# A change to a kernel

A Trainium2 kernel in raw Bass. Each change is traced through the code before it is run; then its result is given, and at the end why.

## The inputs

From the reference program:

~~~python
D_MODEL = 1024
BATCH = 1
SEQ = 512
DEPTH = 2
DEC_BATCH = 1
DEC_SEQ = 32
PAST_LEN = 256
CHUNK = 64
Q_BLOCK = 128
EPS = 1e-6
POOL_GROUPS = 4
POOL_GROUP_DIM = 64
POOL_WIDTH = POOL_GROUPS * POOL_GROUP_DIM
POOL_WINDOWS = (2, 4, 8, 16)
POOL_HIST = 15
MLA_HEADS = 8
MLA_Q_LORA = 256
MLA_KV_LORA = 128
MLA_NOPE = 64
MLA_ROPE = 32
MLA_V = 64
MLA_QK = MLA_NOPE + MLA_ROPE
ROPE_THETA = 10000.0
SB_HEADS = 4
SB_HEAD_DIM = 64
SB_WIDTH = SB_HEADS * SB_HEAD_DIM
N_BRANCH = 3
IN_SPLITS = (POOL_WIDTH, MLA_Q_LORA, MLA_KV_LORA, MLA_ROPE, SB_WIDTH, SB_WIDTH, SB_WIDTH, N_BRANCH * D_MODEL)
IN_COLS = POOL_WIDTH + MLA_Q_LORA + MLA_KV_LORA + MLA_ROPE + 3 * SB_WIDTH + N_BRANCH * D_MODEL
N_GROUPS = 4
EXPERTS_PER_GROUP = 4
N_EXPERTS = N_GROUPS * EXPERTS_PER_GROUP
TOP_K = 2
D_EXPERT = 256
kernel_name = "hybrid_streaming_encoder_step"
~~~

The reference program's inputs, by name, type and shape:

~~~text
x_prompt: float32 [1, 512, 1024]
x_sample: float32 [1, 32, 1024]
cache_mla_latent: float32 [2, 1, 256, 128]
cache_mla_krope: float32 [2, 1, 256, 32]
cache_sb_k: float32 [2, 1, 256, 4, 64]
cache_sb_v: float32 [2, 1, 256, 4, 64]
state_pool: float32 [2, 1, 15, 256]
g_mix_norm: float32 [2, 1024]
w_in: float32 [2, 1024, 4512]
w_pool_lin: float32 [2, 4, 64, 64]
pool_scale: float32 [2, 256]
g_q_lora: float32 [2, 256]
w_uq: float32 [2, 256, 768]
g_kv_lora: float32 [2, 128]
w_ukv: float32 [2, 128, 1024]
g_qk_q: float32 [2, 96]
g_qk_k: float32 [2, 96]
w_br_pool: float32 [2, 256, 1024]
w_br_mla: float32 [2, 512, 1024]
w_br_sb: float32 [2, 256, 1024]
w_out: float32 [2, 1024, 1024]
g_ffn_norm: float32 [2, 1024]
w_router_group: float32 [2, 1024, 4]
b_router_group: float32 [2, 4]
w_router_expert: float32 [2, 1024, 16]
b_router_expert: float32 [2, 16]
w_exp_gate: float32 [2, 16, 1024, 256]
w_exp_up: float32 [2, 16, 1024, 256]
w_exp_down: float32 [2, 16, 256, 1024]
~~~

## The kernel

This version passes the check below. Parts that the changes do not touch are left out, as marked.

~~~python
from contextlib import ExitStack
import numpy as np
import concourse.bass as bass
from concourse import mybir
F32 = mybir.dt.float32
F32R = mybir.dt.float32r
BF16 = mybir.dt.bfloat16
FP16 = mybir.dt.float16
I32 = mybir.dt.int32
U32 = mybir.dt.uint32
ALU = mybir.AluOpType
ACT = mybir.ActivationFunctionType
# ... lines 13 to 15 left out
P = 128
D = 1024
DC = D // P
SEQ, DEC, PAST = 512, 32, 256
T = SEQ + DEC
# ... lines 21 to 24 left out
TO = [0, 128, 256, 384, 512]
NTILE = len(TM)
KM = TM + [128, 128]
KO = TO + [544, 672]
NKT = len(KM)
KEYS = SEQ + DEC + PAST
# ... lines 31 to 34 left out
C_QS, C_KS, C_VS, C_GATE = 672, 928, 1184, 1440
HEADS, NOPE, VD, QK = 8, 64, 64, 96
SBH = 4
HR = ROPE // 2
NE, NG, EPG, DE = 16, 4, 4, 256
# ... lines 40 to 48 left out
UW = 16 + SEQ + 16 + DEC
UP, US = 16, 16 + SEQ + 16
SB_BLOCKS = [(0, 0, 0, 512), (512, 1, 128, 384), (896, 3, 384, 128), (1024, 2, 256, 256)]
SB_SAMPLE = [(1280, 5), (1312, 6), (1344, 4)]
SBC = 1376
NEG = -1e30
MLA_ORDER = [3, 2, 1, 0, 4]
CONST_COLS = [("ID", P), ("NTRI", P), ("STRI", P), ("COS", 80), ("SIN", 80), ("INVC", 32), ("JL", 20), ("VALID", 20), ("STEP", 5), ("TILE", 8), ("E128", 16), ("IOTA", P), ("TOK", 5)]
# ... lines 57 to 63 stand in the diff
def hybrid_streaming_encoder(nc, A, out):
    ctx = ExitStack()
    with ctx:
        def sb(name, shape, dt=F32):
            return ctx.enter_context(nc.sbuf_tensor(name, shape, dt))
        def dram(name, shape, dt=F32):
            return nc.dram_tensor(name, shape, dt, kind="Internal").ap()
        def sem(name, per=0, start=0):
            return (ctx.enter_context(nc.semaphore(name)), per, start)
        con = sb("con", [P, NCONST])
        lat = sb("lat", [P, NKT, KV_LORA])
        krt = sb("krt", [P, NKT, ROPE])
        small = sb("small", [P, 160])
        sums = sb("sums", [P, NTILE, HEADS])
        nmax = sb("nmax", [P, 3])
        kss = sb("kss", [P, 2, HEADS])
        gk_bc = sb("gk_bc", [P, KV_LORA])
        bias_bc = sb("bias_bc", [P, 20])
        hist = sb("hist", [16, POOL_W])
        wpl = sb("wpl", [P, 2, P])
        wrt = sb("wrt", [P, DC, 20])
        pool_out = sb("pool_out", [16, 4 * P])
        ones_b = sb("ones_b", [P, P], BF16)
# ... lines 87 to 95 stand in the diff
        slots = sb("slots", [P, 2 * NTILE], I32)
        shapes = {
            "x_ybr": [P, DC, T],
            "xn": [P, DC, T],
            "qt_ht": [P, DC, T],
# ... lines 101 to 103 left out
            "qs": [P, 2, T],
            "kst": [P, 3 * T],
            "cqT": [P, 2, T],
            "lT": [P, KEYS],
            "vv": [P, NKT, HEADS * VD],
            "work": [P, 6896],
        }
        with ExitStack() as plain:
            (x_ybr, xn, qt_ht, big, ksv, wr, qs, kst_, cqT, lT, vv, work) = (
                plain.enter_context(nc.sbuf_tensor(name, shape, F32)) for name, shape in shapes.items())
        def overlay(shapes, suffix="", dt=F32):
            with ExitStack() as plain:
                return {name: plain.enter_context(nc.sbuf_tensor(name + suffix, shape, dt)) for name, shape in shapes.items()}
# ... lines 117 to 134 left out
        enter_shapes = {"pad_a": [P, 31504], "w_one": [P, 2048], "pad_b": [P, 1760], "rows_lo": [P, DC, T]}
        enter_r = overlay(enter_shapes, "_r", F32R)
        x_r, xn_r, qt_r, big_r, ksv_r, wr_r, qs_r, kst_r, cqT_r, lT_r, vv_r, work_r = (
            sb(f"{name}_r", shape, F32R) for name, shape in shapes.items())
        ybr = x_ybr
        qT = qt_ht
        kst = kst_[:, 0:2 * KEYS].rearrange("p (m n) -> p m n", m=2)
# ... lines 142 to 145 left out
        sb_ = big[:, o + 4 * UW:o + 6 * UW].rearrange("p (m n) -> p m n", m=2)
        yp = work[:, 4200:4200 + 2 * T].rearrange("p (m n) -> p m n", m=2)
        kT = big[:, 0:8 * KEYS].rearrange("p (h n) -> p h n", h=HEADS)
        sq = work[:, 0:2 * 768].rearrange("p (s n) -> p s n", s=2)
        rope_t = work[:, 6144:6144 + 512].rearrange("p (a n) -> p a n", a=4)
# ... lines 151 to 156 stand in the diff
        ot = work[:, 2560:3072]
        sg = work[:, 0:2 * T].rearrange("p (s n) -> p s n", s=2)
        acc = work[:, 2 * T:3 * T]
        tmp = work[:, 3 * T:4 * T]
        hsum = work[:, 4 * T:5 * T]
        xn_lo, ybr_lo = xn_r, x_r
        xn_hi = ([lT_r[:, 0:T], kst_r[:, 2 * T:3 * T], qs_r[:, 0, :], qs_r[:, 1, :]]
                 + [big_r[:, (8 + i) * T:(9 + i) * T] for i in range(4)])
        vv_rows = vv_r[:, :, :].rearrange("p t n -> p (t n)")
        ybr_hi = ([cqT_r[:, 0, :], cqT_r[:, 1, :]] + [vv_rows[:, i * T:i * T + T] for i in range(4)]
                  + [kst_r[:, i * T:i * T + T] for i in range(2)])
        hT_hi = qt_r
        hT_lo = big_r[:, 0:DC * T].rearrange("p (k n) -> p k n", k=DC)
        rows_hi, rows_lo = qt_r, enter_r["rows_lo"]
        w_one = enter_r["w_one"]
        pw_hi = [work_r[:, 0:2048], w_one[:, 0:1280], work_r[:, 2048:4096], work_r[:, 4096:6144], work_r[:, 0:2048], work_r[:, 2048:4096]]
        wsp = [ksv_r[:, :, :].rearrange("p t n -> p (t n)")[:, 0:3072], work_r[:, 3072:6144]]
        gate_hi, gate_lo = ([w[:, o:o + 1024].rearrange("p (k n) -> p k n", k=DC) for w in wsp] for o in (0, 1024))
        brw_hi, brw_lo = ([w[:, o:o + 512].rearrange("p (k n) -> p k n", k=4) for w in wsp] for o in (2048, 2560))
        SPLITS = ([(ybr[:, k, :], ybr_hi[k], ybr_lo[:, k, :]) for k in (0, 1)] + [(xn[:, 0, :], xn_hi[0], xn_lo[:, 0, :])]
# ... lines 177 to 204 left out
        ident = con[:, K_ID:K_ID + P]
        ntri = con[:, K_NTRI:K_NTRI + P]
# ... lines 207 to 217 left out
        ps = ctx.enter_context(nc.psum_tensor("ps", [P, 8, 512], F32))
# ... lines 219 to 296 left out
        kq_rs = sem("kq_rs", 12)
        kq_n = sem("kq_n", 12)
        kq_tp = sem("kq_tp", 12)
        kq_ev = sem("kq_ev", 12)
# ... lines 301 to 310 stand in the diff
        s_mm = sem("s_mm", NU)
        s_max = sem("s_max", NU)
        s_exp = sem("s_exp", NU)
        pt_mm = sem("pt_mm", NU)
# ... lines 315 to 389 left out
        def stand(eng):
            eng.sem_inc(passed[eng.engine][0], 1)
# ... lines 392 to 396 left out
        def f32(ap):
            return ap.bitcast(F32)
# ... lines 399 to 404 left out
        def load_gate_up(l, e, i):
            for m, nm in enumerate(("w_exp_gate", "w_exp_up")):
                src = A[nm].rearrange("l e r c -> (l e) r c")[bass.ds(l * NE + e, 1)]
                nc.sync.dma_start(gu_w[i][:, m], src.rearrange("o (p k) n -> p (o k) n", p=P)).then_inc(gu_in[i][0], 16)
        def load_down(l, e, i):
            src = A["w_exp_down"].rearrange("l e r c -> (l e) r c")[bass.ds(l * NE + e, 1)]
            nc.sync.dma_start(down_w[i], src.rearrange("o (p k) n -> p (o k) n", p=P)).then_inc(dn_in[i][0], 16)
# ... lines 412 to 416 left out
        def _(sp):
            starts(sp, outs)
            def first_cols(l, c):
                lo, n = ((C_Q, 256), (C_KV, 160), (C_KS, 256), (C_VS, 256))[c]
                w = wr[:, c, 0:8 * n].rearrange("p (k n) -> p k n", k=DC)
                src = row(A["w_in"], l)[:, :, lo:lo + n].rearrange("o (k p) n -> p (o k) n", p=P)
                for k in (0, 4):
                    sp.dma_start(w[:, k:k + 4], src[:, k:k + 4]).then_inc(w_in_[c][0], 16)
# ... lines 425 to 427 left out
            def small_loads(l):
                def layer(name):
                    return row(A[name], l)
                with nc.allow_non_contiguous_dma(reason="gains are a few hundred elements"):
                    n_small = 0
                    def load(dst, src):
                        nonlocal n_small
                        n_small += 1
                        sp.dma_start(dst, src).then_inc(smalls[0], 16)
# ... lines 437 to 456 left out
            for l in range(DEPTH):
# ... lines 458 to 460 left out
                def chunk(c, base, pieces, extra=None):
# ... lines 462 to 465 left out
                    for dst, src in pieces:
                        sp.dma_start(dst, src).then_inc(w_in_[s][0], 16)
                def cols(c, name, lo, n):
                    s = c % RING
                    w = wr[:, s, 0:8 * n].rearrange("p (k n) -> p k n", k=DC)
                    src = mat(name)[:, :, lo:lo + n].rearrange("o (k p) n -> p (o k) n", p=P)
                    chunk(c, 0, [(w[:, 0:4], src[:, 0:4]), (w[:, 4:8], src[:, 4:8])])
                if l == 0:
# ... lines 474 to 476 left out
                    sp.wait_ge(dve_fills[0], DVE_FILLS)
# ... lines 478 to 488 left out
                sp.dma_start(row(out["lat_s"], l).rearrange("o b p n -> p (o b n)"), lat[0:DEC, 4, :]).then_inc(outs[0], 16)
                sp.wait_ge(kr_n[0], at(kr_n, l, 1))
                sp.dma_start(row(out["kr_p"], l).rearrange("o b (t p) n -> p (o b t) n", p=P), krt[:, 0:4, :]).then_inc(outs[0], 16)
                sp.dma_start(row(out["kr_s"], l).rearrange("o b p n -> p (o b n)"), krt[0:DEC, 4, :]).then_inc(outs[0], 16)
                sp.wait_ge(tk_ev[0], at(tk_ev, l, 20))
                for nm, c in (("sbk", 0), ("sbv", 256)):
                    sp.dma_start(row(out[nm + "_p"], l).rearrange("o b (t p) h n -> p (o b t) (h n)", p=P),
                                 ksv[:, 0:4, c:c + 256]).then_inc(outs[0], 16)
                    sp.dma_start(row(out[nm + "_s"], l).rearrange("o b p h n -> p (o b h n)"),
                                 ksv[0:DEC, 4, c:c + 256]).then_inc(outs[0], 16)
# ... lines 499 to 502 left out
                with sp.Fori(0, 4) as dp:
                    for b, (nm, k0, k1) in enumerate((("w_br_pool", 0, 2), ("w_br_mla", 2, 6), ("w_br_sb", 6, 8))):
# ... lines 505 to 509 left out
                        src = mat("w_in")[:, :, bass.ds(dp * 256 + (C_GATE + D * b), 256)].rearrange("o (k p) n -> p (o k) n", p=P)
                        sp.dma_start(w[:, 0:4], src[:, 0:4]).then_inc(w_in_[b][0], 16)
                        sp.dma_start(w[:, 4:8], src[:, 4:8]).then_inc(w_in_[b][0], 16)
# ... lines 513 to 561 left out
                if l + 1 < DEPTH:
# ... lines 563 to 568 left out
                    stand(sp)
# ... lines 570 to 572 left out
                with sp.If(pairs > 0):
                    with sp.Fori(0, SPARE // 2) as it:
                        n = spare(it)
                        for s, i in enumerate(SPARE_SLOTS):
                            e = sp.value_load(ints[0:1, bass.ds(it * 2 + s, 1)], min_val=0, max_val=NE - 1)
                            sp.wait_ge(dn_mm[0], at(dn_mm, l, n + (s - 1)))
                            stand(sp)
# ... lines 580 to 583 left out
            for t in range(NTILE):
# ... lines 585 to 587 left out
                else:
                    sp.dma_start(out["y_s"].rearrange("b p n -> p (b n)"), xres[t][0:DEC, :]).then_inc(y_out[0], 16)
# ... lines 590 to 592 left out
        def _(pool):
            for l in range(DEPTH):
                pool.wait_ge(pr_low[0], at(pr_low, l, NTILE))
                stand(pool)
                for k in range(DC):
                    nc.gpsimd.tensor_tensor(xn[:, k, :], f32(rows_hi[:, k, :]), f32(rows_lo[:, k, :]), ALU.add).then_inc(xn_rdy[0], 1)
                if l == 0:
# ... lines 600 to 619 stand in the diff
                        pool.wait_ge(xg_tr[0], at(xg_tr, l, e - 1))
                    stand(pool)
                    pool.indirect_dma_start(xg[:, e % 2, :], None, xrow_d,
                                            bass.IndirectOffsetOnAxis(ap=row_of[:, e:e + 1], axis=0)).then_inc(xg_in[e % 2][0], 16)
# ... lines 624 to 627 left out
                with pool.If(pairs > 0):
                    with pool.Fori(0, SPARE // 2) as it:
                        n = spare(it)
                        for s in range(2):
                            pool.wait_ge(idx_ev[0], at(idx_ev, l, n + (s + 1)))
                            pool.wait_ge(xg_tr[0], at(xg_tr, l, n + (s - 1)))
                            stand(pool)
# ... lines 635 to 640 left out
                stand(pool)
# ... lines 642 to 647 left out
        def _(pe):
            mm = nc.tensor.matmul
# ... lines 650 to 653 left out
            def busy(b, n):
                for _ in range(n):
                    mm(bank(b), ident, con[:, 0:512], start=True, stop=True, skip_group_check=True)
            pe.wait_ge(dve_fills[0], DVE_FILLS)
            for l in range(DEPTH):
# ... lines 659 to 745 left out
                for m in range(2):
                    ins = nc.tensor.transpose(bank(7, P, 16, P * m), u[:, m, UP + SEQ - 16:UP + SEQ], ident)
                    ins = nc.tensor.transpose(bank(7, P, 16, 256 + P * m), u[:, m, US + DEC - 16:US + DEC], ident)
                ins.then_inc(h_tr[0], 1)
                pe.wait_ge(tp_ev[0], at(tp_ev, l, 10))
                for m in range(2):
                    for h in range(2):
                        ins = mm(bank(2 * m + h, HALF), wpl[:, m, :], yp[:, m, h * HALF:(h + 1) * HALF], start=True, stop=True)
# ... lines 754 to 756 left out
                def kq_products(n):
# ... lines 758 to 760 left out
                    if n < 7:
# ... lines 762 to 764 left out
                        for h in range(2):
                            ins = mm(bank(b + h, 512, m), lT[:, KO[t]:KO[t] + m], wr[:, 2, 512 * h:512 * h + 512], start=True, stop=True)
                    else:
# ... lines 768 to 770 left out
                        for h in range(2):
                            for k in range(2):
                                ins = mm(bank(b + h, 384, m), cqT[:, k, TO[t]:TO[t] + m],
                                         wr[:, 3, 768 * k + 384 * h:768 * k + 384 * h + 384], start=(k == 0), stop=(k == 1))
                    ins.then_inc(kq_mm[0], 1)
                zf = ps[:, :, :].rearrange("p b n -> p (b n)")
                def zcol(h, lo, n, m=P):
                    return zf[0:m, 1536 * (h % 2) + lo:1536 * (h % 2) + lo + n]
                def z_products(h):
# ... lines 780 to 791 stand in the diff
                for n in range(12):
                    if n < 10:
                        kq_products(n + 2)
                    m = KM[n] if n < 7 else TM[n - 7]
                    if n == 11:
                        pe.wait_ge(kq_raw[0], at(kq_raw, l, 12))
                        z_products(0)
                    if n >= 2:
                        pe.wait_ge(kq_ev[0], at(kq_ev, l, n - 1))
                    if n == 10:
                        busy(4, 2)
                    pe.wait_ge(kq_n[0], at(kq_n, l, n + 1))
                    if m < P:
                        stand(pe)
                    for h in range(HEADS):
# ... lines 807 to 831 stand in the diff
                        pe.wait_ge(sv_ev[0], at(sv_ev, l, 2))
                    v = 256 + 64 * h
                    for i, (lo, kt_, q0, nq) in enumerate(SB_BLOCKS):
                        mm(ps[pb:pb + 64, 6, q0:q0 + nq], ksv[:, kt_, v:v + 64], a_[:, lo:lo + nq],
                           start=(i == 0), stop=(i == 3), skip_group_check=True)
                    for i, (lo, kt_) in enumerate(SB_SAMPLE):
                        m = KM[kt_]
                        ins = mm(ps[pb:pb + 64, 7, 0:DEC], ksv[0:m, kt_, v:v + 64], a_[0:m, lo:lo + DEC],
                                 start=(i == 0), stop=(i == 2), skip_group_check=True)
                    ins.then_inc(sv_mm[0], 1)
# ... lines 842 to 860 stand in the diff
                    t, h = MLA_ORDER[n // HEADS], n % HEADS
                    if n >= 3:
                        pe.wait_ge(s_exp[0], at(s_exp, l, n - 2))
                    m = TM[t]
                    q = qT[0:QK, h, TO[t]:TO[t] + m]
                    if t < 4:
                        nk = P * (t + 1)
                        mm(bank(n % 3, nk), q, kT[0:QK, h, 0:nk], start=True, stop=False, skip_group_check=True)
                        ins = mm(bank(n % 3, 64, P, nk - 64), halfrow[:, :], negrow[:, :], start=False, stop=True, skip_group_check=True)
                    else:
                        ins = mm(bank(n % 3, 288, m), q, kT[0:QK, h, SEQ:KEYS], start=True, stop=True)
                    ins.then_inc(s_mm[0], 1)
                def turn(n):
# ... lines 874 to 877 left out
                    if t == 4:
                        stand(pe)
                    if t < 4:
                        for j in range(t + 1):
                            ins = nc.tensor.transpose(bank(3 + n % 2, P, P, P * j), pr[:, n % 3, P * j:P * j + P], ident)
                    else:
                        for j, lo in ((1, 32), (2, 160)):
                            nc.tensor.transpose(bank(3 + n % 2, DEC, P, DEC * j), pr[0:DEC, n % 3, lo:lo + P], ident[0:DEC, 0:DEC])
                        ins = nc.tensor.transpose(bank(3 + n % 2, DEC, DEC, 0), pr[0:DEC, n % 3, 0:DEC], ident[0:DEC, 0:DEC])
# ... lines 887 to 999 left out
                pe.wait_ge(dve_fills[0], DVE_FILLS + 2)
# ... lines 1001 to 1095 left out
        def _(act):
# ... lines 1097 to 1101 left out
            act.dma_start(xres[4][0:DEC, :], A["x_sample"].rearrange("b p n -> p (b n)")).then_inc(rows_in[4][0], 16)
            act.wait_ge(dve_fills[0], DVE_FILLS)
# ... lines 1104 to 1107 left out
            for l in range(DEPTH):
                def rms(t, src, junk, ss, r_, x_s, sq_s, ln_s, rs_s):
                    m = TM[t]
                    act.wait_ge(x_s[0], at(x_s, l, t + 1))
                    f(junk[0:m, :], src[0:m, :], ACT.Square, accum_out=ss[0:m, t:t + 1]).then_inc(sq_s[0], 1)
# ... lines 1113 to 1115 left out
                    f(r_[0:m, t:t + 1], r_[0:m, t:t + 1], ACT.Exp, scale=-0.5).then_inc(rs_s[0], 1)
# ... lines 1117 to 1127 left out
                def projected(g, t, c):
# ... lines 1129 to 1135 left out
                    src = ps[r0:r0 + m, g % 6, 0:n]
                    if c < 2:
                        w = (Q_LORA, KV_LORA)[c]
                        f(dst[:, 0:w], src[:, 0:w], ACT.Square, accum_out=lss[0:m, 5 * c + t:5 * c + t + 1]).then_inc(lss_rdy[0], 1)
                        act.wait_ge(lss_rdy[0], at(lss_rdy, l, g + 1))
                    f(dst, src, ACT.Copy).then_inc(tk_ev[0], 1)
# ... lines 1142 to 1169 left out
                f(lrs[:, :], lrs[:, :], ACT.Exp, scale=-0.5).then_inc(lrs_rdy[0], 1)
# ... lines 1171 to 1179 left out
                for m in range(2):
# ... lines 1181 to 1183 left out
                    f(u[:, m, UP + HALF:UP + SEQ], ps[:, b + 1, 0:SEQ - HALF], ACT.Copy).then_inc(u_ev[0], 1)
                    f(u[:, m, US:US + DEC], ps[:, b + 1, SEQ - HALF:HALF], ACT.Copy).then_inc(u_ev[0], 1)
                for m in range(2):
                    act.wait_ge(cm_mm[0], at(cm_mm, l, m + 3))
                    f(halves(qs[:, m, :]), banks(4 + 2 * m), ACT.Copy, scale=0.125).then_inc(qs_ev[0], 1)
# ... lines 1189 to 1204 left out
                def kq_rstd(n):
# ... lines 1206 to 1209 left out
                    f(kss[0:m, n % 2], kss[0:m, n % 2], ACT.Exp, scale=-0.5).then_inc(kq_rs[0], 1)
                def kq_evac(n):
                    act.wait_ge(kq_tp[0], at(kq_tp, l, n + 1))
                    if n < 7:
                        dst, m, gain = kT[0:QK, :, KO[n]:KO[n] + KM[n]], KM[n], gains[0:QK, G_K:G_K + 1]
# ... lines 1215 to 1220 left out
                for n in range(12):
# ... lines 1222 to 1224 left out
                    if n >= 3:
                        act.wait_ge(kq_tp[0], at(kq_tp, l, n - 2))
# ... lines 1227 to 1237 left out
                kq_rstd(11)
                kq_evac(10)
                zf = ps[:, :, :].rearrange("p b n -> p (b n)")
                def softplus_tail(h):
# ... lines 1242 to 1247 stand in the diff
                    f(zs, zs, ACT.Exp, scale=-1.0).then_inc(z_act[0], 1)
                    act.wait_ge(z_act[0], at(z_act, l, 3 * h + 2))
                    f(zs, zs, ACT.Ln, bias=1.0).then_inc(z_act[0], 1)
                def high(j):
                    src, dst, _ = SPLITS[j]
                    f(dst, src, ACT.Copy).then_inc(sp_hi[0], 1)
                def gate_high(s, slot, lo):
                    src = wr[:, slot, :].rearrange("p (k n) -> p k n", k=DC)[:, :, lo:lo + P]
                    f(gate_hi[s], src, ACT.Copy).then_inc(g_hi[0], 1)
# ... lines 1257 to 1260 left out
                act.wait_ge(pl_ev[0], at(pl_ev, l, 2))
                for j in range(3):
                    high(j)
                for h in range(SBH):
                    act.wait_ge(sfx_mm[0], at(sfx_mm, l, h + 1))
                    if h >= 2:
                        act.wait_ge(sv_mm[0], at(sv_mm, l, h - 1))
                    f(aa[:, h % 2], zf[:, 1536 * (h % 2):1536 * (h % 2) + SBC], ACT.Exp).then_inc(a_raw[0], 1)
                    if h + 2 < SBH:
                        softplus_tail(h + 2)
                    if h % 2:
                        act.wait_ge(sv_mm[0], at(sv_mm, l, h + 1))
                        f(ybr[:, 6 + h // 2, 0:SEQ], ps[:, 6, :], ACT.Copy).then_inc(sv_ev[0], 1)
                        f(ybr[:, 6 + h // 2, SEQ:T], ps[:, 7, 0:DEC], ACT.Copy).then_inc(sv_ev[0], 1)
                def out_rows(i):
# ... lines 1276 to 1278 left out
                for n in range(NU):
# ... lines 1280 to 1284 left out
                    f(pr[0:m, n % 3, 0:nk], ps[0:m, n % 3, 0:nk], ACT.Exp, bias=nmax[0:m, n % 3:n % 3 + 1],
# ... lines 1286 to 1357 left out
                f(r_eg, r_eg, ACT.Exp).then_inc(rt_x[0], 1)
                act.wait_ge(rt_e[0], at(rt_e, l, 2))
                f(r_e2, r_e2, ACT.Exp).then_inc(rt_x[0], 1)
# ... lines 1361 to 1405 left out
        def _(dve):
            v_ = nc.vector
            starts(dve, br_pr, g_lo, b_lo)
            nfill = 0
            def fill(ap, val):
                nonlocal nfill
                nfill += 1
# ... lines 1413 to 1419 stand in the diff
            fill(small[:, :], 1.0)
            fill(hist[0:1, :], 0.0)
            fill(wpl[:, :, :], 0.0)
            fill(rt[:, :], 0.0)
            fill(ints[:, :], 0)
            fill(kst[:, :, :], 0.0)
            dve.wait_ge(dve_fills[0], nfill)
            fill(eps, EPS)
            assert nfill == DVE_FILLS, nfill
# ... lines 1429 to 1431 left out
            def merge(l, t):
                m = TM[t]
                dve.wait_ge(gath[t][0], at(gath[t], l, 32))
                v_.scalar_tensor_tensor(out=xres[t][0:m, :], in0=g1[t][0:m, :], scalar=r_w1[0:m, t:t + 1], in1=xres[t][0:m, :],
                                        op0=ALU.mult, op1=ALU.add).then_inc(cb_1[0], 1)
                dve.wait_ge(cb_1[0], at(cb_1, l, t + 1))
                v_.scalar_tensor_tensor(out=xres[t][0:m, :], in0=g2[t][0:m, :], scalar=r_w2[0:m, t:t + 1], in1=xres[t][0:m, :],
                                        op0=ALU.mult, op1=ALU.add).then_inc(x_in[0], 1)
            for l in range(DEPTH):
# ... lines 1441 to 1446 left out
                def tt(o_, a, b, op):
                    return v_.tensor_tensor(o_, a, b, op)
                def scaled(t, dst, gain, r_, rs_s, x_s, turned):
                    m = TM[t]
                    dve.wait_ge(rs_s[0], at(rs_s, l, t + 1))
                    dst, src, gain = (ap[0:m, :] for ap in (dst, xres[t], gain))
                    if turned:
                        dst = dst.rearrange("p (k i) -> p k i", k=DC)
                        src, gain = (ap.rearrange("p (i k) -> p k i", k=DC) for ap in (src, gain))
                    v_.scalar_tensor_tensor(out=dst, in0=src, scalar=r_[0:m, t:t + 1], in1=gain, op0=ALU.mult, op1=ALU.mult).then_inc(x_s[0], 1)
                dve.wait_ge(outs[0], at(outs, l, 0))
                def chunk_low(c):
                    n = 8 * (160 if c == 1 else 256)
                    dve.wait_ge(pw_high[0], at(pw_high, l, c + 1))
                    tt(wr_r[:, c % RING, 0:n], wr[:, c % RING, 0:n], f32(pw_hi[c][:, 0:n]), ALU.subtract).then_inc(pw_low[0], 1)
                def turned_low(t):
                    m = TM[t]
                    dve.wait_ge(pr_high[0], at(pr_high, l, t + 1))
                    tt(rows_lo[:, :, TO[t]:TO[t] + m].rearrange("p (b k) n -> p b k n", b=2),
                       ps[:, 6:8, :].rearrange("p b (k n) -> p b k n", k=4)[:, :, :, 0:m],
                       f32(rows_hi[:, :, TO[t]:TO[t] + m]).rearrange("p (b k) n -> p b k n", b=2), ALU.subtract).then_inc(pr_low[0], 1)
# ... lines 1468 to 1486 left out
                    if t == 2:
                        dve.wait_ge(x_in[0], at(x_in, l, NTILE))
                        v_.memset(toka[:, 4, 384:416], 0.0)
                chunk_low(2)
# ... lines 1491 to 1496 stand in the diff
                v_.tensor_scalar(gains[0:QK, G_Q:G_Q + 1], gains[0:QK, G_Q:G_Q + 1], QK ** -0.5, None, ALU.mult).then_inc(gpre[0], 1)
                v_.memset(u[:, :, 0:16], 0.0).then_inc(gpre[0], 1)
                dve.wait_ge(lrs_rdy[0], at(lrs_rdy, l, 1))
                for t in range(NTILE):
                    m = TM[t]
                    v_.tensor_scalar(toka[0:m, t, 0:256], toka[0:m, t, 0:256], lrs[0:m, t:t + 1], None, ALU.mult).then_inc(cq_n[0], 1)
                    v_.scalar_tensor_tensor(out=lat[0:m, t, :], in0=toka[0:m, t, 256:384], scalar=lrs[0:m, 5 + t:6 + t],
                                            in1=gk_bc[0:m, :], op0=ALU.mult, op1=ALU.mult).then_inc(lat_n[0], 1)
                x1, x2 = toka[:, :, 384:400], toka[:, :, 400:416]
                rk = rope_t[:, :, 0:80].rearrange("p a (t n) -> p a t n", t=5)
                tt(rk[:, 0], x1, cos, ALU.mult)
                tt(rk[:, 1], x2, sin, ALU.mult)
                tt(rk[:, 2], x1, sin, ALU.mult)
                link(tt(rk[:, 3], x2, cos, ALU.mult))
                tt(krt[:, 0:5, 0:HR], rk[:, 0], rk[:, 1], ALU.subtract)
# ... lines 1512 to 1525 left out
                for g, w in enumerate(WINDOWS):
                    q, m, s_ = 64 * (g % 2), g // 2, (sa, sb_)[g % 2]
                    for lo, n, dst in ((UP + 16, SEQ - 16, 16), (US, DEC, SEQ)):
                        v_.scalar_tensor_tensor(out=yp[q:q + 64, m, dst:dst + n], in0=s_[q:q + 64, m, lo:lo + n], scalar=1.0 / w,
                                                in1=u[q:q + 64, m, lo:lo + n], op0=ALU.mult, op1=ALU.subtract)
                    tt(yp[q:q + 64, m, 0:16], s_[q:q + 64, m, UP:UP + 16], invc[q:q + 64, m, :], ALU.mult)
                link(v_.memset(small[:, 44:45], 0.0))
                tt(yp[:, :, 0:16], yp[:, :, 0:16], u[:, :, UP:UP + 16], ALU.subtract).then_inc(yp_rdy[0], 1)
                def kq_scale(n):
# ... lines 1535 to 1537 left out
                    tt(k3, k3, kss[0:m, n % 2].unsqueeze(2).to_broadcast([m, HEADS, QK]), ALU.mult).then_inc(kq_n[0], 1)
# ... lines 1539 to 1543 left out
                for n in range(12):
# ... lines 1545 to 1552 left out
                    else:
# ... lines 1554 to 1558 left out
                        tt(r[:, 0], x1, c_, ALU.mult)
                        tt(r[:, 1], x2, s_, ALU.mult)
                        tt(r[:, 2], x1, s_, ALU.mult)
                        link(tt(r[:, 3], x2, c_, ALU.mult))
                        tt(x1, r[:, 0], r[:, 1], ALU.subtract)
# ... lines 1564 to 1569 left out
                def low(j):
                    src, hi, lo = SPLITS[j]
                    dve.wait_ge(sp_hi[0], at(sp_hi, l, j + 1))
                    tt(lo, src, f32(hi), ALU.subtract).then_inc(sp_lo[0], 1)
                def gate_low(s, slot, lo):
                    src = wr[:, slot, :].rearrange("p (k n) -> p k n", k=DC)[:, :, lo:lo + P]
                    tt(gate_lo[s], src, f32(gate_hi[s]), ALU.subtract).then_inc(g_lo[0], 1)
# ... lines 1577 to 1586 stand in the diff
                    t = MLA_ORDER[n // HEADS]
                    m, nk = TM[t], (P * (t + 1) if t < 4 else 288)
                    dve.wait_ge(s_mm[0], at(s_mm, l, n + 1))
                    if n >= 3:
                        dve.wait_ge(s_exp[0], at(s_exp, l, n - 2))
                    v_.tensor_reduce(nmax[0:m, n % 3:n % 3 + 1], ps[0:m, n % 3, 0:nk], AX, ALU.max, negate=True).then_inc(s_max[0], 1)
                def normalise(i):
# ... lines 1594 to 1598 left out
                    tt(ot[0:m, :].rearrange("p (h n) -> p h n", h=HEADS), ps[0:m, 5 + i % 2, :].rearrange("p (h n) -> p h n", h=HEADS),
                       sums[0:m, t, :].unsqueeze(2).to_broadcast([m, HEADS, VD]), ALU.mult).then_inc(o_nrm[0], 1)
                neg_max(0)
                neg_max(1)
                for n in range(NU):
# ... lines 1604 to 1611 left out
                    else:
                        v_.tensor_copy(pt[:, n % 2, DEC:3 * DEC], ps[:, 3 + n % 2, DEC:3 * DEC])
                        v_.tensor_copy(pt[0:DEC, n % 2, 0:DEC], ps[0:DEC, 3 + n % 2, 0:DEC]).then_inc(pt_ev[0], 1)
# ... lines 1615 to 1626 left out
                def out_low(h, k):
                    dve.wait_ge(wo_hi[0], at(wo_hi, l, DC * h + k + 1))
                    tt(wo_low[h][k], wo_raw[h][k], f32(wo_high[h][k]), ALU.subtract).then_inc(wo_lo[0], 1)
                def branches(dp, last):
                    for v in range(6):
# ... lines 1632 to 1635 left out
                        tt(brw_lo[v % 2][:, 0:k1 - k0, :], wr[:, 3, :].rearrange("p (k n) -> p k n", k=DC)[:, k0:k1, P * (v // 3):P * (v // 3) + P],
                           f32(brw_hi[v % 2][:, 0:k1 - k0, :]), ALU.subtract).then_inc(b_lo[0], 1)
# ... lines 1638 to 1647 left out
                        tt(halves(acc if b == 0 else tmp), halves(sg[:, v % 2, :]), ps[:, q:q + 2, 0:HALF], ALU.mult).then_inc(br_pr[0], 1)
# ... lines 1649 to 1652 left out
                        if b == 2:
# ... lines 1654 to 1656 left out
                            tt(hT_lo[:, dt, :].rearrange("p o n -> p (o n)"), hsum, f32(hT_hi[:, dt, :].rearrange("p o n -> p (o n)")),
                               ALU.subtract).then_inc(h_lo[0], 1)
# ... lines 1659 to 1677 left out
                def weights_low(n, s, i, halves_):
                    for h in halves_:
                        dve.wait_ge(gu_up[0], at(gu_up, l, n * 2 + (h + 1)))
                        tt(gu_low[i][:, :, 4 * h:4 * h + 4, :], gu_w[i][:, :, 4 * h:4 * h + 4, :],
                           f32(gu_high[s][h]).rearrange("p k m n -> p m k n"), ALU.subtract).then_inc(gu_dn[0], 1)
# ... lines 1683 to 1707 left out
                tt(r_eg, by_tile(r_lg)[:, :, 0, :], largest(r_mx)[:, :, 0:1].to_broadcast([P, NTILE, 4]), ALU.subtract).then_inc(rt_e[0], 1)
# ... lines 1709 to 1713 left out
                v_.scalar_tensor_tensor(out=r_sel.rearrange("p t e -> p (t e)"), in0=ps[:, 5, 0:80], scalar=1.0, in1=oh_b[:, 0:80],
                                        op0=ALU.add, op1=ALU.mult).then_inc(sel_rdy[0], 1)
# ... lines 1716 to 1764 left out
                def rows_low(n, s):
                    dve.wait_ge(xg_up[0], at(xg_up, l, n + 1))
                    tt(xg_lo[s].rearrange("p (b k) n -> p b k n", b=2), ps[:, 0:2, :].rearrange("p b (k n) -> p b k n", k=4),
                       f32(xg_hi[s]).rearrange("p (b k) n -> p b k n", b=2), ALU.subtract).then_inc(xg_dn[0], 1)
                def gated(n, s):
                    dve.wait_ge(eh_sg[0], at(eh_sg, l, n + 1))
                    tt(hh[:, s], hh[:, s], ps[:, 2 + s, 0:DE], ALU.mult).then_inc(eh_g[0], 1)
                    dve.wait_ge(eh_g[0], at(eh_g, l, n + 1))
                    tt(hp[:, s].rearrange("p (k j) -> p j k", k=2), hh[:, s].rearrange("p (j k) -> p j k", k=2),
                       ps[:, 2 + s, DE:2 * DE].rearrange("p (j k) -> p j k", k=2), ALU.mult).then_inc(eh_h[0], 1)
# ... lines 1775 to 1868 left out
def kernel(**inputs):
# ... lines 1870 to 1876 left out
    for name, a in given.items():
        arrays[f"in_{name}"] = a
        A[name] = nc.dram_tensor(f"in_{name}", a.shape, mybir.dt.from_np(a.dtype), kind="ExternalInput").ap()
# ... lines 1880 to 1884 left out
~~~

## The check

Each version is built for the chip and then run in the instruction-level simulator with its race detector on. The run must end, and the outputs must be finite and agree with the reference within bounds. A version can fail by a data race, a semaphore race, a deadlock, NaN or inf, wrong values, a read of memory that it has not written, or a refusal by the build. The simulator fills memory that was never written with NaN and refuses most reads of bytes that still belong to an earlier tile. The race detector takes semaphore waits and drains, with what follows from them, as order. Queue order serves between TensorE's matmuls and transposes, except in the row-tile case below; on another engine it does not order a compute instruction's write after an earlier compute instruction's read, whatever the distance. It also counts as data races, when nothing orders them, two engines on one PSUM bank and 32-partition quadrant, reads included; two matmuls from different row tiles of one tiling mode into one bank and quadrant; and two Pool instructions in which different Q7 cores both read or both write the same 16 partitions, the cores being counted from each operand's start partition. A wait on an engine's compute instruction covers its earlier compute instructions. Most reads of SBUF or PSUM bytes last written under another tensor's name are refused, padding included.

## Change 1, to the kernel above

~~~diff
--- before.py
+++ after.py
@@ -57,7 +57,7 @@
 K_ID, K_NTRI, K_STRI, K_COS, K_SIN, K_INVC, K_JL, K_VALID, K_STEP, K_TILE, K_E128, K_IOTA, K_TOK = (
     sum(n for _, n in CONST_COLS[:i]) for i in range(len(CONST_COLS)))
 NCONST = sum(n for _, n in CONST_COLS)
-DVE_FILLS = 13
+DVE_FILLS = 12
 DVE_LINKS = 53
 def at(sem_per, layer, n):
     return layer * sem_per[1] + (n + sem_per[2])
@@ -87,9 +87,11 @@
         stri_b = sb("stri_b", [P, P], BF16)
         tok_h = sb("tok_h", [P, NTILE], FP16)
         oh_b = sb("oh_b", [P, 96], BF16)
-        nones = sb("nones", [P, P])
+        sums_r = sb("sums_r", [P, 2, P], F32R)
         negrow = sb("negrow", [1, 64], BF16)
         halfrow = sb("halfrow", [1, P], BF16)
+        ident_b = sb("ident_b", [P, P], BF16)
+        late_b = sb("late_b", [P, P], BF16)
         rt = sb("rt", [P, 1252 + 80])
         ints = sb("ints", [P, SPARE + 1], I32)
         row_of = sb("row_of", [P, NE + 2], I32)
@@ -151,6 +153,8 @@
         kw = work[:, 2048:2048 + 3 * HEADS * QK].rearrange("p (s n) -> p s n", s=3)
         zs = work[:, 0:SBC]
         sp_ = work[:, SBC:2 * SBC]
+        sp_low = work_r[:, SBC:2 * SBC]
+        sp_high = [work_r[:, 4 * SBC:5 * SBC], x_r[:, 2:5, :].rearrange("p k n -> p (k n)")[:, 0:SBC]]
         aa = work[:, 2 * SBC:4 * SBC].rearrange("p (s n) -> p s n", s=2)
         pr = work[:, 0:1536].rearrange("p (s n) -> p s n", s=3)
         pt = work[:, 1536:2560].rearrange("p (s n) -> p s n", s=2)
@@ -301,10 +305,10 @@
         z_mm = sem("z_mm", SBH)
         z_act = sem("z_act", 3 * SBH)
         sp_raw = sem("sp_raw", SBH)
-        sp_rdy = sem("sp_rdy", 3 * SBH)
+        sp_rdy = sem("sp_rdy", 2 * SBH)
+        masks_b = sem("masks_b")
         sfx_mm = sem("sfx_mm", SBH)
         a_raw = sem("a_raw", SBH)
-        a_rdy = sem("a_rdy", 3 * SBH)
         sv_mm = sem("sv_mm", SBH)
         sv_ev = sem("sv_ev", 4)
         NU = NTILE * HEADS
@@ -600,20 +604,6 @@
                     pool.wait_ge(cm_mm[0], 4)
                     for t in range(NE, TILES):
                         pool.dma_start(rows_d[t * P:(t + 1) * P, :], A["zeros"]).then_inc(xs_zero[0], 16)
-                for h in range(SBH):
-                    for src, raw, rdy in ((sp_, sp_raw, sp_rdy), (aa[:, h % 2], a_raw, a_rdy)):
-                        pool.wait_ge(raw[0], at(raw, l, h + 1))
-                        stand(pool)
-                        d = src[:, 0:1024].rearrange("p (b n) -> p b n", b=2)[:, :, 0:P]
-                        nc.gpsimd.affine_select(out=d, in_=d, compare_op=ALU.is_gt, fill=0.0, base=0,
-                                                pattern=[[0, 2], [1, P]], channel_multiplier=-1).then_inc(rdy[0], 1)
-                        d = src[:, 896:1152]
-                        nc.gpsimd.affine_select(out=d.rearrange("p (b n) -> p b n", b=2), in_=d.rearrange("p (b n) -> p b n", b=2),
-                                                compare_op=ALU.is_gt, fill=0.0, base=0,
-                                                pattern=[[0, 2], [1, P]], channel_multiplier=-1).then_inc(rdy[0], 1)
-                        d = src[:, 1344:1376]
-                        nc.gpsimd.affine_select(out=d, in_=d, compare_op=ALU.is_gt, fill=0.0, base=0,
-                                                pattern=[[1, 32]], channel_multiplier=-1).then_inc(rdy[0], 1)
                 def gather(e):
                     pool.wait_ge(idx_ev[0], at(idx_ev, l, e + 1))
                     if e >= 2:
@@ -780,12 +770,16 @@
                     t, pb = h // 2, 64 * (h % 2)
                     if h >= 2:
                         pe.wait_ge(a_raw[0], at(a_raw, l, h - 1))
+                    if h == 0:
+                        pe.wait_ge(masks_b[0], 4)
                     for lo, kt_, q0, nq in SB_BLOCKS:
                         mm(zcol(h, lo, nq), kst[pb:pb + 64, t, KO[kt_]:KO[kt_] + P], qs[pb:pb + 64, t, q0:q0 + nq],
                            start=(lo in (0, 512, 1024)), stop=True, skip_group_check=True)
                     for lo, kt_ in SB_SAMPLE:
-                        ins = mm(zcol(h, lo, DEC), kst[pb:pb + 64, t, KO[kt_]:KO[kt_] + P], qs[pb:pb + 64, t, SEQ:T],
-                                 start=False, stop=True, skip_group_check=True)
+                        mm(zcol(h, lo, DEC), kst[pb:pb + 64, t, KO[kt_]:KO[kt_] + P], qs[pb:pb + 64, t, SEQ:T],
+                           start=False, stop=True, skip_group_check=True)
+                    for lo, n in ((0, P), (512, P), (896, P), (1024, P), (1344, DEC)):
+                        ins = mm(zcol(h, lo, n), ident_b[:, :], late_b[:, 0:n], start=False, stop=True, skip_group_check=True)
                     ins.then_inc(z_mm[0], 1)
                 kq_products(0)
                 kq_products(1)
@@ -807,25 +801,28 @@
                         ins = nc.tensor.transpose(bank(4 + 2 * (n % 2) + h // 4, m, QK, P * (h % 4)),
                                                   kw[0:m, n % 3, QK * h:QK * h + QK], ident[0:m, 0:m])
                     ins.then_inc(kq_tp[0], 1)
-                def add(h, w, lo, src, n):
-                    return mm(zcol(h, lo, n), w, sp_[:, src:src + n], start=False, stop=True, skip_group_check=True)
-                def suffix(h):
-                    pe.wait_ge(sp_rdy[0], at(sp_rdy, l, 3 * h + 3))
-                    w1, wa = ntri, nones[:, :]
-                    for lo, n in ((0, 512), (512, 384), (896, 128), (1024, 256), (1280, 32), (1312, 32), (1344, 32)):
-                        add(h, w1, lo, lo, n)
-                    add(h, wa, 128, 512, 384)
-                    add(h, wa, 256, 1024, 256)
-                    add(h, wa, 384, 896, 128)
-                    add(h, wa, 512 + 128, 1024, 256)
-                    add(h, wa, 512 + 256, 896, 128)
-                    add(h, wa, 1024 + 128, 896, 128)
-                    add(h, wa, 1280, 1312, 32)
-                    add(h, wa, 1280, 1344, 32)
-                    ins = add(h, wa, 1312, 1344, 32)
-                    ins.then_inc(sfx_mm[0], 1)
+                def add(h, w, lo, part, src, n):
+                    return mm(zcol(h, lo, n), sums_r[:, w, :], part[:, src:src + n], start=False, stop=True, skip_group_check=True)
+                def suffix(h, part):
+                    for lo, n in ((0, 512), (512, 384), (896, 128), (1024, 256), (1280, 96)):
+                        add(h, 0, lo, part, lo, n)
+                    add(h, 1, 128, part, 512, 384)
+                    add(h, 1, 256, part, 1024, 256)
+                    add(h, 1, 384, part, 896, 128)
+                    add(h, 1, 512 + 128, part, 1024, 256)
+                    add(h, 1, 512 + 256, part, 896, 128)
+                    add(h, 1, 1024 + 128, part, 896, 128)
+                    add(h, 1, 1280, part, 1312, 32)
+                    add(h, 1, 1280, part, 1344, 32)
+                    return add(h, 1, 1312, part, 1344, 32)
+                def suffix_high(h):
+                    pe.wait_ge(sp_rdy[0], at(sp_rdy, l, 2 * h + 1))
+                    suffix(h, sp_high[h % 2])
+                def suffix_low(h):
+                    pe.wait_ge(sp_rdy[0], at(sp_rdy, l, 2 * h + 2))
+                    suffix(h, sp_low).then_inc(sfx_mm[0], 1)
                 def sb_values(h):
-                    pe.wait_ge(a_rdy[0], at(a_rdy, l, 3 * h + 3))
+                    pe.wait_ge(a_raw[0], at(a_raw, l, h + 1))
                     a_ = aa[:, h % 2]
                     pb = 64 * (h % 2)
                     if h == 2:
@@ -842,19 +839,16 @@
                 pe.wait_ge(kq_ev[0], at(kq_ev, l, 11))
                 z_products(1)
                 pe.wait_ge(kq_ev[0], at(kq_ev, l, 12))
-                for h in range(SBH):
-                    if h == 0:
-                        busy(6, 2)
-                    if h == 3:
-                        pe.wait_ge(a_raw[0], at(a_raw, l, 3))
-                        busy(0, 3)
-                    suffix(h)
-                    if h == 0:
-                        busy(6, 1)
-                    if h:
-                        sb_values(h - 1)
-                    if h + 2 < SBH:
-                        z_products(h + 2)
+                busy(6, 2)
+                suffix_high(0)
+                busy(6, 1)
+                suffix_low(0)
+                for h in range(1, SBH):
+                    suffix_high(h)
+                    if h + 1 < SBH:
+                        z_products(h + 1)
+                    suffix_low(h)
+                    sb_values(h - 1)
                 sb_values(SBH - 1)
                 pe.wait_ge(sv_ev[0], at(sv_ev, l, 4))
                 def scores(n):
@@ -1242,6 +1236,7 @@
                     z = zf[:, 1536 * (h % 2):1536 * (h % 2) + SBC]
                     act.wait_ge(z_mm[0], at(z_mm, l, h + 1))
                     if h:
+                        act.wait_ge(sp_rdy[0], at(sp_rdy, l, 2 * h - 1))
                         act.wait_ge(sp_raw[0], at(sp_raw, l, h))
                     f(zs, z, ACT.Abs).then_inc(z_act[0], 1)
                     act.wait_ge(z_act[0], at(z_act, l, 3 * h + 1))
@@ -1413,7 +1408,6 @@
                 v_.memset(ap, val).then_inc(dve_fills[0], 1)
             fill(ones_b[:, :], 1.0)
             fill(oh_b[:, :], 0.0)
-            fill(nones[:, :], -1.0)
             fill(negrow[:, :], NEG)
             fill(halfrow[:, 0:64], 1.0)
             fill(halfrow[:, 64:128], 0.0)
@@ -1491,6 +1485,10 @@
                 chunk_low(3)
                 if l == 0:
                     dve.wait_ge(consts_in[0], 16)
+                    v_.tensor_copy(ident_b[:, :], ident).then_inc(masks_b[0], 1)
+                    v_.tensor_scalar(late_b[:, :], ntri, -NEG, None, ALU.mult).then_inc(masks_b[0], 1)
+                    v_.tensor_copy(sums_r[:, 0, :], ntri).then_inc(masks_b[0], 1)
+                    v_.tensor_scalar(sums_r[:, 1, :], ntri, 0.0, -1.0, ALU.mult, ALU.add).then_inc(masks_b[0], 1)
                     v_.tensor_copy(stri_b[:, :], stri).then_inc(dve_fills[0], 1)
                     v_.tensor_copy(tok_h[:, :], con[:, K_TOK:K_TOK + 5]).then_inc(dve_fills[0], 1)
                 dve.wait_ge(smalls[0], at(smalls, l, 288))
@@ -1577,10 +1575,16 @@
                 zf = ps[:, :, :].rearrange("p b n -> p (b n)")
                 for h in range(SBH):
                     dve.wait_ge(z_act[0], at(z_act, l, 3 * h + 3))
+                    z = zf[:, 1536 * (h % 2):1536 * (h % 2) + SBC]
+                    if h >= 2:
+                        dve.wait_ge(sfx_mm[0], at(sfx_mm, l, h - 1))
+                    v_.scalar_tensor_tensor(out=sp_high[h % 2], in0=z, scalar=0.0, in1=zs, op0=ALU.max, op1=ALU.add).then_inc(sp_rdy[0], 1)
                     if h:
                         dve.wait_ge(sfx_mm[0], at(sfx_mm, l, h))
-                    v_.scalar_tensor_tensor(out=sp_, in0=zf[:, 1536 * (h % 2):1536 * (h % 2) + SBC], scalar=0.0, in1=zs,
-                                            op0=ALU.max, op1=ALU.add).then_inc(sp_raw[0], 1)
+                    v_.scalar_tensor_tensor(out=sp_, in0=z, scalar=0.0, in1=zs, op0=ALU.max, op1=ALU.add).then_inc(sp_raw[0], 1)
+                    dve.wait_ge(sp_raw[0], at(sp_raw, l, h + 1))
+                    dve.wait_ge(sp_rdy[0], at(sp_rdy, l, 2 * h + 1))
+                    tt(sp_low, sp_, f32(sp_high[h % 2]), ALU.subtract).then_inc(sp_rdy[0], 1)
                     if 1 <= h < 4:
                         low(h - 1)
                 def neg_max(n):
~~~

### Trace

1. The diff, in order.
- `DVE_FILLS` goes from 13 to 12.
- `nones` is replaced by `sums_r` [P,2,P] F32R; `ident_b` and `late_b` (BF16) are new.
- New views: `sp_low` = work_r 1376:2752, and `sp_high` = work_r 5504:6880 and x_r chunks 2 to 4 (1376 of 1632 columns).
- `sp_rdy` goes from 12 to 8 per layer, `masks_b` is new, `a_rdy` is gone.
- Pool loses its `affine_select` loop.
- `z_products` waits on `masks_b` and adds five mask matmuls.
- `suffix` splits into `suffix_high` and `suffix_low`, and `sb_values` waits on `a_raw`.
- The PE head loop is reordered.
- ACT `softplus_tail` gains a wait on `sp_rdy`.
- DVE loses one fill, gains four constant writes, and now makes `sp_high`, `sp_` and `sp_low` per head.

2. Fill count. The printed fills are `ones_b`, `oh_b`, `negrow`, two halves of `halfrow`, `small`, `hist`, `wpl`, `rt`, `ints`, `kst` and `eps`: 5 + 6 + 1 = 12. The `nfill == DVE_FILLS` assertion holds. The two copies of `stri_b` and `tok_h` keep their place as `DVE_FILLS + 2`.

3. New constants. `ident_b`, `late_b` and both halves of `sums_r` are fully written by DVE under their own names, after `consts_in`. Each increments `masks_b`, giving 4. PE waits for 4 in `z_products(0)`, before the first read. The second half is ntri * 0 + (-1) = -1, the old `nones`. Growth is 1024 + 256 + 256 - 512 = 1024 bytes per partition; the total cannot be formed from the printed lines.

4. Do the masks equal the removed selects? The selects kept q > k in columns 0:128, 512:640, 896:1152 and 1344:1376. `ntri` is the inclusive suffix-sum weight, so it would be -1 for k >= q; the line that builds it is left out. `late_b` is then -1e30 exactly there. The matmuls hit lo = 0, 512, 896, 1024 with 128 columns and 1344 with 32: the same columns. Masked z is about -1e30, Abs gives 1e30, Exp(-1e30) = 0, Ln(1) = 0 and max(z,0) = 0, so softplus is 0. The later Exp gives 0 too. No NaN arises.

5. Accumulation bits. `zcol(0)` covers banks 0 to 2. Starts at 0, 512 and 1024 clear each bank once; the block at 896 lands in bank 1 after the start at 512. The mask matmuls use start=False on columns already written, so they add, as the Trainium skill's PSUM page states for a set bit. These have K=128 against K=64 for the scores, so they are not two row tiles of one tiling mode.

6. New storage. `sp_high[0]` overlaps `rope_t` (6144:6656) but ends at 6880, below 6896, and starts past `aa` (5504) and `yp` (5288). Rope values must be finished before `kq_scale` can use them. `sp_high[1]` takes x_r chunks 2 to 4; pool values live in chunks 0 and 1 and the stick-breaking heads write 6 and 7. Both slots are written and read under the F32R name. `sp_low` is written over `sp_` element for element under work_r, and PE reads it under work_r.

7. Slot reuse. `sp_high[h % 2]` is rewritten at h=2 after `sfx_mm` 1, which closes head 0's readers. `sp_` at h=1 waits for `sfx_mm` 1, covering PE's reading of `sp_low` for head 0. At h=3 the waits are `sfx_mm` 2 and 3. ACT rewrites `zs` for head h only after `sp_raw` h and `sp_rdy` 2h-1, so both DVE readers are done. These reuses close.

8. Does the new order deadlock? PE at h=1 runs `suffix_high(1)` (`sp_rdy` 3), `z_products(2)` (`a_raw` 1), `suffix_low(1)` (`sp_rdy` 4), `sb_values(0)` (`a_raw` 1). ACT gives `a_raw` 1 after `sfx_mm` 1, already issued in `suffix_low(0)`. At h=2, `z_products(3)` needs `a_raw` 2, which needs `sfx_mm` 2 and ACT's tail(2), fed by `z_mm` 3. At h=3, `suffix_high(3)` needs `sp_rdy` 7, from z_act 12 through `z_mm` 4. ACT's wait for `sv_mm` 2 comes after tail(3), and PE reaches `sb_values(1)` after `suffix_low(2)`. No cycle.

9. PSUM order between DVE and PE, head 0 of layer 0. DVE waits z_act 3 and issues
`v_.scalar_tensor_tensor(out=sp_high[h % 2], in0=z, ...).then_inc(sp_rdy[0], 1)`, so `sp_rdy` becomes 1. It then issues
`v_.scalar_tensor_tensor(out=sp_, in0=z, ...).then_inc(sp_raw[0], 1)`, which reads z again, banks 0 to 2, all 128 partitions. PE runs `busy(6, 2)` and then `pe.wait_ge(sp_rdy[0], at(sp_rdy, l, 2 * h + 1))`, that is 1, and `suffix(h, sp_high[h % 2])` accumulates into `zcol(0, 0, 512)`, bank 0, and on to banks 1 and 2. Is the second DVE read finished by then?

10. Candidate closing lines. The wait for value 1 is met by the first instruction alone; the second increments `sp_raw`, on which PE does not wait in `suffix_high`. DVE's waits for `sp_raw` h+1 and `sp_rdy` 2h+1 stand after the second read and only protect the subtraction. `busy(6, 2)` is before the PE wait and touches bank 6. ACT's `sp_raw` wait in tail(1) feeds z_act 6, not PE's wait for value 1. `suffix_low` waits for `sp_rdy` 2, but every high matmul is issued before it. Nothing orders the read against the writes.

11. Other heads. At h=1 DVE's high read takes `sp_rdy` to 3, then `sp_` reads banks 3 to 5. PE's `suffix_high(1)` waits for exactly 3 and writes banks 3 to 5. The wait for `sfx_mm` 1 concerns head 0's `suffix_low`, which PE issues before `suffix_high(1)`, so it holds nothing back. At h=3, value 7 repeats the pattern. In layer 1, head 0 waits for 8 + 1 = 9, again only the first read.

12. Consequence. The Trainium skill's PSUM page says that a TensorE write and a VectorE read in one bank and quadrant at one time collide. Even apart in time, `sp_` could take z already reduced by the high suffix sums, so the subtraction of `sp_high` from it would be off. The order is missing in the semaphores themselves, so it does not depend on the schedule.

13. Weighing. Fills, masks, slot reuse and the wait chain hold on the printed lines; space cannot be totalled. The certain fault is the second read of z by DVE against PE's `suffix_high` writes, first met at head 0 of layer 0. The forecast is a data race on PSUM banks 0 to 2, ahead of any comparison of values.

Verdict before the run: it fails with a data race (chance of passing: 4 in 100).

### Result

The version failed with a data race.

~~~text
PsumBankConflict: PSUM bank conflict (core 0): PE WRITE(ps) and the earlier DVE READ(ps) both use PSUM bank 0, partitions 0-31, and nothing orders them: the earlier instruction is DVE instruction #143 and engine PE is only synchronized with DVE instructions through #142.
Prior Instruction I-11517 : DVE TensorScalarPtr out=[dt.float32@work_set+1376:[[6896, 128], [1, 1376]]] in=[dt.float32@ps_set:[[4096, 128], [1, 1376]], 0, dt.float32@work_set:[[6896, 128], [1, 1376]]] op0=AluOpType.max reverse0=False op1=AluOpType.add reverse1=False apply_transpose=False is_tensor_scalar_addr=False is_scalar_tensor_tensor=True is_tensor_tensor_scan=False negate_second_output=False  update:S[sp_raw]++1
Current Instruction I-2183 :  PE Matmult wait:S[sp_rdy]>=1 out=[dt.float32@ps_set:[[4096, 128], [1, 512]]] in=[dt.float32r@work_r_set+5504:[[6896, 128], [1, 512]], dt.float32r@sums_r_set:[[256, 128], [1, 128]]] start_tensor_calc=False stop_tensor_calc=True tile_size=(128, 128) tile_position=(0, 0) 
~~~

## Trying a fix

Step 9 already found this: the prior instruction is DVE's write of `sp_` at work+1376, #143, and PE, held only by `sp_rdy` >= 1, is synchronized through #142, the `sp_high` write. PE must also wait for `sp_raw` h+1 before the high suffix matmuls, at every head.

~~~diff
--- before.py
+++ after.py
@@ -818,4 +818,5 @@
                 def suffix_high(h):
                     pe.wait_ge(sp_rdy[0], at(sp_rdy, l, 2 * h + 1))
+                    pe.wait_ge(sp_raw[0], at(sp_raw, l, h + 1))
                     suffix(h, sp_high[h % 2])
                 def suffix_low(h):
~~~

The `sp_raw` increment sits on the second read of z, so PE's new wait orders both DVE reads before the high sums in either set of banks. DVE's `sp_` needs only `sfx_mm` h, issued by `suffix_low(h - 1)` earlier, so no cycle appears; increment counts and space do not change. What remains is a fault hidden behind the first, in the reuse of `x_r` and `work_r` or in the mask's values, which rest on left-out lines. Chance of passing: 86 in 100.

The patched version passed the check.

The pass confirms that the added wait removes the reported conflict, and that no other fault stops the simulated run; the patched version was not run on a chip. It cures the fault and gives up only the overlap of the high sums with DVE's second read of `z`. PE's `sp_rdy` wait in `suffix_high` is now redundant. The forecast's "needs only `sfx_mm` h" is false: `sp_` also follows DVE's wait for `z_act` 3h+3.

## Why change 1 failed

The rule, from the check and the message, is that a wait on an engine's compute instruction covers the instruction whose increment meets it and that engine's earlier compute instructions, not a later one. Before the change DVE read `z` once per head. That read incremented `sp_raw`, Pool waited for it before its selects, and PE waited for Pool's `sp_rdy` 3h+3, so every suffix matmul followed the read.

A chip could be harmed too (not run): the Trainium skill's PSUM page says that a TensorE write and a VectorE read in one bank and quadrant at once raise `PSUM_COLLISION`, and colliding reads mostly return wrong data.

The trace in hindsight. Steps 9 and 10 decided it. The recounts hold: 12 fills, 1024 bytes of net growth, the waits 1, 3 and 7, and the layer 1 wait 9. Step 4 rests on the left-out lines that build `ntri`, and step 6 on left-out rope lines. The failing run shows head 0 only; that heads 1 to 3 and layer 1 had the same gap, as step 11 says, follows from the code. The patched version leaves the masks of steps 3 to 5 and the slots of steps 6 and 7 as they were, so its pass supports them under this check. It adds one wait to the chain of step 8, and the chain still ends.

To carry over. When a change makes one engine read a PSUM region twice before another engine overwrites it, check that some wait of the overwriting engine is met only by the last read's increment or by one ordered after it. A wait on the first read's increment alone leaves the second read unordered.
